# A change to a kernel

A Trainium2 kernel in Tile. Each change is traced through the code before it is run; then its result is given, and at the end why.

## The inputs

From the reference program:

~~~python
D_MODEL = 1024
BATCH = 1
SEQ = 2048
DEPTH = 1
CONV_WIDTH = D_MODEL // 2
CONV_K = 3
RWKV_WIDTH = D_MODEL - CONV_WIDTH
HEAD_SIZE = 64
RWKV_HEADS = RWKV_WIDTH // HEAD_SIZE
D_DECAY_LORA = 64
D_AAA_LORA = 64
D_GATE_LORA = 128
D_FF = -(-8 * D_MODEL // (3 * 256)) * 256
N_MOD = 6
DEEPNORM_ALPHA = (2.0 * DEPTH) ** 0.25
DEEPNORM_BETA = (8.0 * DEPTH) ** -0.25
LN_EPS = 1e-5
GN_EPS = 64e-5
N_CONV_COLS = 3 * CONV_WIDTH
N_SHIFT_COLS = 3 * RWKV_WIDTH + D_DECAY_LORA + D_AAA_LORA + D_GATE_LORA
N_IN_COLS = N_CONV_COLS + N_SHIFT_COLS
kernel_name = "hymba_conv_rwkv7_deepnorm_adaln"
_drawn_inputs = setup_inputs
def setup_inputs(seed: int = 0) -> dict:
    key = jax.random.key(seed)
    ks = jax.random.split(key, 24)
    def nrm(k, shape, scale):
        return jax.random.normal(k, shape, jnp.float32) * scale
    L, D = DEPTH, D_MODEL
    return {
        "x": nrm(ks[0], (BATCH, SEQ, D), 1.0),
        "c": nrm(ks[1], (BATCH, D), 1.0),
        "w_mod": nrm(ks[2], (L, D, N_MOD * D), 0.1 * D ** -0.5),
        "b_mod": nrm(ks[3], (L, N_MOD * D), 0.02),
        "w_in": nrm(ks[4], (L, D, N_IN_COLS), D ** -0.5),
        "conv_w": nrm(ks[5], (L, CONV_K, CONV_WIDTH), CONV_K ** -0.5),
        "mu_shift": jax.random.uniform(ks[6], (L, N_SHIFT_COLS), jnp.float32),
        "w0": jax.random.uniform(ks[7], (L, RWKV_WIDTH), jnp.float32, -5.0, -1.0),
        "w_decay_up": nrm(ks[8], (L, D_DECAY_LORA, RWKV_WIDTH), 0.1 * D_DECAY_LORA ** -0.5),
        "a0": nrm(ks[9], (L, RWKV_WIDTH), 0.1),
        "a_up": nrm(ks[10], (L, D_AAA_LORA, RWKV_WIDTH), 0.1 * D_AAA_LORA ** -0.5),
        "g_up": nrm(ks[11], (L, D_GATE_LORA, RWKV_WIDTH), D_GATE_LORA ** -0.5),
        "k_k": 0.85 + nrm(ks[12], (L, RWKV_WIDTH), 0.02),
        "k_a": 1.0 + nrm(ks[13], (L, RWKV_WIDTH), 0.02),
        "r_k": nrm(ks[14], (L, RWKV_HEADS, HEAD_SIZE), 0.1),
        "lnx_g": 1.0 + nrm(ks[15], (L, RWKV_WIDTH), 0.02),
        "lnx_b": nrm(ks[16], (L, RWKV_WIDTH), 0.02),
        "w_out": nrm(ks[17], (L, D, D), DEEPNORM_BETA * D ** -0.5),
        "ln1_g": 1.0 + nrm(ks[18], (L, D), 0.02),
        "ln1_b": nrm(ks[19], (L, D), 0.02),
        "w_ffn_in": nrm(ks[20], (L, D, 2 * D_FF), D ** -0.5),
        "w_ffn_out": nrm(ks[21], (L, D_FF, D), DEEPNORM_BETA * D_FF ** -0.5),
        "ln2_g": 1.0 + nrm(ks[22], (L, D), 0.02),
        "ln2_b": nrm(ks[23], (L, D), 0.02),
    }
def setup_inputs(seed=0):
    import zlib
    import numpy as np
    out = dict(_drawn_inputs(seed))
    spreads = {}
    factors = {'w_decay_up': 8.0,
     'a0': 7.069,
     'a_up': 7.212,
     'k_k': 32.986,
     'k_a': 8.0,
     'lnx_g': 23.344,
     'lnx_b': 24.348,
     'ln1_g': 2.793,
     'ln1_b': 2.72,
     'ln2_g': 7.95,
     'ln2_b': 8.219}
    for name, (base, spread) in spreads.items():
        noise = np.random.default_rng([zlib.crc32(name.encode()), seed]).standard_normal(out[name].shape)
        drawn = base * np.exp(spread * noise) if base else spread * noise
        out[name] = __import__('jax').numpy.asarray(drawn.astype(out[name].dtype))
    for name, factor in factors.items():
        out[name] = (out[name] * factor).astype(out[name].dtype)
    return out
~~~

## The kernel

This version passes the check below. Parts that the changes do not touch are left out, as marked.

~~~python
import collections
import functools
import itertools
import math
from contextlib import ExitStack
import concourse.bass as bass
import concourse.tile as tile
from concourse import mybir
from concourse._compat import with_exitstack
F32 = mybir.dt.float32
F32R = mybir.dt.float32r
AF = mybir.ActivationFunctionType
ALU = mybir.AluOpType
AX = mybir.AxisListType
PSUM = bass.MemoryType.PSUM
DRAM = bass.MemoryType.DRAM
P = 128
D = 1024
KT = D // P
S = 2048
DFF = 2816
FT = DFF // P
FK = FT // 2
FFS = [k + h * FK for k in range(FK) for h in range(2)]
NQ = 4
QT = S // NQ
C = 64
NC_Q = QT // C
NHP = 4
HB = 16
HT = 1024
MMB, RBB = 3, 2
ORDER = (
# ... lines 34 to 38 left out
FIRST = 8
AHEAD = 3
MOD_ACT = (0, 1)
MOD_AT = {(0, i): (2 + i,) for i in range(4)}
D_SS, D_B, D_SC, D_PQ, D_U, D_S, D_X, D_PT, D_G = 3.5, 6.0, 4.0, 34.0, 1.7, 1.85, 0.8, 12.0, 2.5
MM = 0.216
ALPHA = 2.0 ** 0.25
LN_EPS = 1e-5
GN_EPS = 64e-5
KAPPA = 0.5 * math.exp(-0.5)
V_W0, V_A0, V_KK, V_KA, V_RK, V_LG, V_LB = 0, 4, 8, 12, 16, 20, 24
V_MU = 28
V_CW = 42
V_LN1G, V_LN1B = 54, 62
V_BMOD = 70
NV = 118
K_ID, K_BLK, K_MASK, K_RST = 0, 128, 256, 512
NK = 1024
class Interleave:
    def __init__(self):
        self.now, self.tasks = 0.0, []
    def spawn(self, task):
        self.tasks.append([self.now, None, task])
    def side(self):
        for t in self.tasks:
            if t[0] <= self.now and (t[1] is None or t[1]()):
                try:
                    cost, wait, *cond = next(t[2])
                except StopIteration:
                    self.tasks.remove(t)
                    return True
                self.now += cost
                t[0], t[1] = self.now + wait, cond[0] if cond else None
                return True
        return False
    def __call__(self, stream):
        more = True
        while more or self.tasks:
            if self.side():
                continue
            cost = next(stream, 0) if more else None
            if cost == 0:
                more = False
            elif cost is not None:
                self.now += cost
            elif self.tasks and not self.side():
                self.now = min(t[0] for t in self.tasks if t[0] > self.now)
# ... lines 86 to 106 left out
):
    nc = tc.nc
    act, dve, pool, pe = nc.scalar, nc.vector, nc.gpsimd, nc.tensor
    load = nc.sync.dma_start
    const = ctx.enter_context(tc.tile_pool(name="const", bufs=1))
    dram = ctx.enter_context(tc.tile_pool(name="dram", bufs=1, space=DRAM))
    psum = ctx.enter_context(tc.tile_pool(name="psum", bufs=1, space=PSUM))
    yT = dram.tile([KT, P, S], F32, name="yT")
    h2d = dram.tile([KT, P, S], F32, name="h2d")
    xhd = dram.tile([S, D], F32, name="xhd")
    gtd = dram.tile([D], F32, name="gtd")
    fd = dram.tile([S // HT, 7, FK, P, 512], F32, name="fd")
    vecs = const.tile([P, NV], F32, name="vecs")
    load(out=vecs, in_=vec)
    cs = const.tile([P, KT], F32, name="cs")
    load(out=cs, in_=cT)
    kst = const.tile([P, NK], F32, name="kst")
    ident = kst[:, K_ID:K_ID + P]
    blk = kst[:, K_BLK:K_BLK + P]
    mask = kst[:, K_MASK:K_MASK + 2 * P]
    rst = kst[:, K_RST:K_RST + QT]
    ones = const.tile([P, P], F32, name="ones")
    dve.memset(ones, 1.0)
    nhalf = const.tile([P, 16], F32, name="nhalf")
    dve.memset(nhalf, -0.5)
    pmod = const.tile([P, 40], F32, name="pmod")
    sh1, sc1p, gt1p, sh2, sc2 = (pmod[:, 8 * i:8 * i + 8] for i in range(5))
    s_c = const.tile([P, KT], F32, name="s_c")
    th_c = const.tile([P, KT], F32, name="th_c")
# ... lines 136 to 138 left out
    def mm_tile(name):
        return psum.tile([P, 512], F32, tag="mm", name=name, bufs=MMB)
    def mod_sum(j, acc):
        for kt in range(KT):
            for n in range(2):
                ns = slice(n * 512, (n + 1) * 512)
                w = lnp.tile([P, 512], F32, tag="xr", name=f"wm{j}_{kt}_{n}", bufs=2)
                load(out=w, in_=wmod2[j - 2, kt, :, ns])
                sk = s_c[:, kt:kt + 1]
                if kt == 0:
                    act.activation(acc[:, ns], w, AF.Identity, scale=sk)
                elif n in MOD_ACT:
                    act.activation(w, w, AF.Identity, scale=sk)
                    pool.tensor_tensor(out=acc[:, ns], in0=w, in1=acc[:, ns], op=ALU.add)
                else:
                    dve.scalar_tensor_tensor(out=acc[:, ns], in0=w, scalar=sk, in1=acc[:, ns],
                                             op0=ALU.mult, op1=ALU.add)
    def mod_cols(j, acc):
        ps = mm_tile(f"psm{j}")
        for n in range(KT):
            pe.matmul(ps[:, n:n + 1], acc[:, n * P:(n + 1) * P], ones[:, 0:1], start=True, stop=True)
        dve.tensor_tensor(out=pmod[:, j * 8:j * 8 + 8], in0=ps[:, :KT],
                          in1=vecs[:, V_BMOD + j * 8:V_BMOD + j * 8 + 8], op=ALU.add)
    def mod_row(acc, bpool):
        for n in range(2):
            ns = slice(n * 512, (n + 1) * 512)
            ps = mm_tile(f"psm5_{n}")
            pe.matmul(ps, ones, acc[:, ns], start=True, stop=True)
            br = bpool.tile([1, 512], F32, tag="cg", name=f"br{n}", bufs=1)
            load(out=br, in_=rows[4, ns].unsqueeze(0))
            dve.scalar_tensor_tensor(out=br, in0=ps[0:1, :], scalar=1.0, in1=br, op0=ALU.add, op1=ALU.add)
            load(out=gtd[ns].unsqueeze(0), in_=br)
    def split(hi, lo, raw, lo_eng=None):
        act.copy(out=hi, in_=raw)
        (lo_eng or pool).tensor_sub(lo, raw, hi)
    def mm3(ps, lh, ll, rh, rl, start, stop):
        pe.matmul(ps, lh, rh, start=start, stop=False)
        pe.matmul(ps, lh, rl, start=False, stop=False)
        pe.matmul(ps, ll, rh, start=False, stop=stop)
    wp = ctx.enter_context(tc.tile_pool(name="wp", bufs=1))
    hp_ = ctx.enter_context(tc.tile_pool(name="hp", bufs=1))
    lnp = ctx.enter_context(tc.tile_pool(name="lnp", bufs=1))
    s2 = const.tile([P, 8], F32, name="s2")
    b2 = const.tile([P, 8], F32, name="b2")
    def f512(tag, name, bufs, dt=F32):
        return wp.tile([P, 512], dt, tag=tag, name=name, bufs=bufs)
    def half_weight(src, name):
        raw = f512("raw", "r" + name, 3)
        load(out=raw, in_=src)
        wh = f512("wh", "h" + name, 4, F32R)
        wl = f512("wl", "l" + name, 4, F32R)
        split(wh, wl, raw)
        return wh, wl
    def dense(mov, *tiles):
        pss = [mm_tile("d" + name) for _, name in tiles]
        for h in range(2):
            ws = [half_weight(w[:, 4 * h:4 * h + 4, :].rearrange("p k c -> p (k c)"), f"{name}_{h}")
                  for w, name in tiles]
            for k in range(4):
                kk, ks = 4 * h + k, slice(k * P, (k + 1) * P)
                for ps, (wh, wl) in zip(pss, ws):
                    for i, (l, r) in enumerate(((wh, mov[kk][0]), (wh, mov[kk][1]), (wl, mov[kk][0]))):
                        pe.matmul(ps, l[:, ks], r, start=kk == 0 and i == 0, stop=kk == KT - 1 and i == 2)
                        yield MM
        return pss
    def hpair(name):
        return [hp_.tile([P, QT], F32R, tag="hT", name=name + x, bufs=HB) for x in "hl"]
    def temp(name):
        return hp_.tile([P, 512], F32, tag="hT", name=name, bufs=HB)
    def norm_stats(z, u):
        st = lnp.tile([P, 2, 6], F32, tag="st", name="st" + u, bufs=5)
        for n in range(2):
            dve.bn_stats(out=st[:, n, :], in_=z[:, n * 512:(n + 1) * 512])
        return norm_scale(st, u)
    def norm_scale(st, u):
        mv = lnp.tile([P, 2], F32, tag="mv", name="mv" + u, bufs=2)
        dve.bn_aggr(out=mv, in_=st)
        rs = lnp.tile([P, 2], F32, tag="rs", name="rs" + u, bufs=2)
        pool.tensor_scalar(rs[:, 0:1], mv[:, 1:2], LN_EPS, None, ALU.add)
        pool.tensor_tensor(out=rs[:, 0:1], in0=rs[:, 0:1], in1=nhalf[:, 0:1], op=ALU.pow)
        dve.scalar_tensor_tensor(out=rs[:, 1:2], in0=mv[:, 0:1], scalar=-1.0, in1=rs[:, 0:1],
                                 op0=ALU.mult, op1=ALU.mult)
        return rs
    def out_proj(q, spawn):
        qs = slice(q * QT, (q + 1) * QT)
        ys = []
        for k in range(KT):
            raw = lnp.tile([P, QT], F32, tag="xr", name=f"yr{q}_{k}", bufs=2)
            load(out=raw, in_=yT[k, :, qs])
            hi, lo = hpair(f"y{q}_{k}")
            split(hi, lo, raw, dve)
            ys.append((hi, lo))
        xz = lnp.tile([P, 4, D], F32, tag="xz", name=f"xz{q}", bufs=1)
        load(out=xz, in_=x[qs, :].rearrange("(a p) d -> p a d", p=P))
        def add(n, mt):
            yield 0, 1.2
            pst = psum.tile([P, 4, P], F32, tag="rb", bufs=RBB, name=f"mtt{q}_{n}")
            for a in range(4):
                pe.transpose(pst[:, a, :], mt[:, a * P:(a + 1) * P], ident)
            xs = xz[:, :, n * P:(n + 1) * P]
            dve.scalar_tensor_tensor(out=xs, in0=xs, scalar=ALPHA, in1=pst, op0=ALU.mult, op1=ALU.add)
            yield 0.45, 0
        def norm():
            yield 0, 3.0
            for a in range(4):
# ... lines 244 to 248 left out
                hb = lnp.tile([P, KT, P], F32, tag="hb", name=f"hb{q}_{a}", bufs=1)
                yield 0, 5.0 if a else 7.0
                for n in range(2):
                    ps = psum.tile([P, 4, P], F32, tag="rb", bufs=RBB, name=f"ht{q}_{a}_{n}")
                    for i in range(4):
                        k = 4 * n + i
                        pe.transpose(ps[:, i, :], z[:, k * P:(k + 1) * P], ident)
                    for i in range(4):
                        k = 4 * n + i
# ... lines 258 to 261 left out
        for ns in ((0, 1), (2,), (3,), (4,), (5,), (6, 7)):
            pss = yield from dense(ys, *((wout[n], f"o{q}_{n}") for n in ns))
            for n, ps in zip(ns, pss):
                mt = lnp.tile([P, QT], F32, tag="mt", name=f"mt{q}_{n}", bufs=1)
# ... lines 266 to 268 left out
    with ExitStack() as ph1:
        rw = ph1.enter_context(tc.tile_pool(name="rw", bufs=1))
        dsc = ph1.enter_context(tc.tile_pool(name="dsc", bufs=1, space=DRAM))
        def first_mods():
            macc = lnp.tile([P, 4, D], F32, tag="xz", name="macc0", bufs=1)
            slots = (("ST", 2, rw), ("ST", 2, rw), ("Ns", 1, rw), ("BK", 1, rw), ("VS", 2, rw), ("VS", 2, rw),
                     ("hb", 1, lnp))
            def loads():
                for i in range(2 * KT):
                    if i < 3:
                        w = macc[:, 1 + i, :]
                    else:
                        tag, bufs, pool_ = slots[(i - 3) % len(slots)]
                        w = pool_.tile([P, KT * P], F32, tag=tag, name=f"wm0_{i}", bufs=bufs)
                    load(out=w, in_=wmod1[1 - i % 2, i // 2])
                    yield w
            left = loads()
            ws = [next(left) for _ in range(4)]
            yield
            for n in range(KT):
                ws += itertools.islice(left, max(0, FIRST - len(ws)))
                ps = mm_tile(f"psm0_{n}")
                acc = macc[:, 0, n * P:(n + 1) * P]
                for j in (1, 0):
                    w = ws.pop(0)
                    acc = macc[:, 0, n * P:(n + 1) * P] if j else rw.tile([P, P], F32, tag="Xs", name=f"acc{n}", bufs=2)
                    for kt in range(KT):
                        wk, sk = w[:, kt * P:(kt + 1) * P], s_c[:, kt:kt + 1]
                        if not (j or n % 2):
                            pe.matmul(ps[:, j:j + 1], wk, sk, start=kt == 0, stop=kt == KT - 1)
                        elif kt == 0:
                            dve.tensor_scalar(acc, wk, sk, None, ALU.mult)
                        else:
                            dve.scalar_tensor_tensor(out=acc, in0=wk, scalar=sk, in1=acc, op0=ALU.mult, op1=ALU.add)
                    if j or n % 2:
                        pe.matmul(ps[:, j:j + 1], acc, ones[:, 0:1], start=True, stop=True)
                b = vecs[:, V_BMOD + n:V_BMOD + n + 9:8]
                dve.tensor_tensor(out=sh1[:, n:n + 1], in0=ps[:, 0:1], in1=b[:, 0:1], op=ALU.add)
                dve.scalar_tensor_tensor(out=sc1p[:, n:n + 1], in0=ps[:, 1:2], scalar=1.0, in1=b[:, 1:2],
                                         op0=ALU.add, op1=ALU.add)
                if n == KT - 1:
                    late_loads()
                yield
        mods = first_mods()
        next(mods)
        omu = rw.tile([P, 14], F32, name="omu")
        dve.tensor_scalar(omu, vecs[:, V_MU:V_MU + 14], -1.0, 1.0, ALU.mult, ALU.add)
        mu = vecs[:, V_MU:V_MU + 14]
        hvec = rw.tile([P, 24], F32, name="hvec")
# ... lines 318 to 321 left out
        dve.tensor_scalar(nkk, vecs[:, V_KK:V_KK + 4], -1.0, None, ALU.mult)
        dve.tensor_scalar(kah, vecs[:, V_KA:V_KA + 4], 0.5, None, ALU.mult)
        dve.tensor_scalar(omka, vecs[:, V_KA:V_KA + 4], -0.5, 1.0, ALU.mult, ALU.add)
        k_k = vecs[:, V_KK:V_KK + 4]
        uph = rw.tile([P, 512], F32R, name="uph")
        upl = rw.tile([P, 512], F32R, name="upl")
        gu = rw.tile([P, 512], F32, name="gu")
        carry = rw.tile([P, 2, 14], F32, name="carry")
        dve.memset(carry, 0.0)
        zcar = rw.tile([P, 4, 2], F32, name="zcar")
        dve.memset(zcar, 0.0)
        Sst = [rw.tile([P, C], F32, name=f"Sst{i}") for i in range(NHP)]
        for i in range(NHP):
            pool.memset(Sst[i], 0.0)
        Az = rw.tile([P, NC_Q, 2, C], F32, name="Az")
        pool.memset(Az, 0.0)
        Rzs = [rw.tile([P, NC_Q, 2, C], F32, name=f"Rz{i}") for i in range(2)]
        for i in range(2):
            pool.memset(Rzs[i], 0.0)
        Gfs = [rw.tile([P, NC_Q, C], F32, name=f"Gf{i}") for i in range(2)]
        Gds = [dsc.tile([4, NC_Q, 32, 32], F32, name=f"Gd{i}") for i in range(2)]
        for i in range(2):
            pool.memset(Gfs[i], 0.0)
        def late_loads():
            load(out=kst, in_=cst)
            raw = f512("raw", "upraw", 3)
            load(out=raw, in_=wup)
            split(uph, upl, raw)
            load(out=gu, in_=gup)
            for i in range(2):
                load(out=Gds[i].rearrange("b c s t -> (b c s) t").rearrange("(p a) t -> p (a t)", p=P),
                     in_=Gfs[i][:, 0:4, :])
        def t2k(tag, name, bufs=1, dt=F32):
            return rw.tile([P, QT], dt, tag=tag, name=name, bufs=bufs)
        def shifted(q, ps, i, o):
            a = t2k("A", "A", 1)
            act.activation(a, ps, AF.Identity, scale=omu[:, i:i + 1])
            m = mu[:, i:i + 1]
            dve.scalar_tensor_tensor(out=o[:, 1:QT], in0=ps[:, 0:QT - 1], scalar=m, in1=a[:, 1:QT],
                                     op0=ALU.mult, op1=ALU.add)
            dve.scalar_tensor_tensor(out=o[:, 0:1], in0=carry[:, q % 2, i:i + 1], scalar=m, in1=a[:, 0:1],
                                     op0=ALU.mult, op1=ALU.add)
            act.copy(out=carry[:, 1 - q % 2, i:i + 1], in_=ps[:, QT - 1:QT])
        def c3(ap):
            return ap.rearrange("p (c t) -> p c t", t=C)
        def unit(n, q, hp, r, kx, vx, lo):
            u = f"{q}_{hp}"
            th, tl, sg = lo
            def until(what, i):
                return lambda: i < 0 or (what, i) in done
            v = vx[:, 0:QT]
            cols = slice(hp * P, (hp + 1) * P)
            psz = mm_tile("z" + u)
            mm3(psz, uph[0:64, cols], upl[0:64, cols], th[0:64, :], tl[0:64, :], True, True)
            tz = t2k("tz", "tz" + u)
            act.activation(tz, psz, AF.Tanh, bias=w0h[:, hp:hp + 1], scale=0.5)
            dve.tensor_scalar(tz, tz, 1.0, None, ALU.add)
            cum = tz
            dve.tensor_tensor_scan(cum, rst, tz, 0.0, op0=ALU.mult, op1=ALU.add)
            Pi = t2k("Pi", "Pi" + u)
            act.activation(Pi, cum, AF.Exp, scale=KAPPA)
            psa = psum.tile([P, 512], F32, tag="rb", bufs=RBB, name="a" + u)
            mm3(psa, uph[64:128, cols], upl[64:128, cols], th[64:128, :], tl[64:128, :], True, True)
            ta = t2k("ta", "ta" + u)
            act.activation(ta, psa, AF.Tanh, bias=a0h[:, hp:hp + 1], scale=0.5)
            nb = t2k("nb", "nb" + u)
            dve.tensor_scalar(nb, ta, kkh[:, hp:hp + 1], kkh[:, hp:hp + 1], ALU.mult, ALU.add)
            mk = ta
            dve.tensor_scalar(mk, ta, kah[:, hp:hp + 1], omka[:, hp:hp + 1], ALU.mult, ALU.add)
            sq = t2k("sq", "sq" + u)
            act.activation(sq, kx, AF.Square, scale=k_k[:, hp:hp + 1])
            yield 1.3, D_SS
            pss = psum.tile([P, NC_Q], F32, tag="rb", bufs=RBB, name="ss" + u)
            for c in range(NC_Q):
                for h in range(2):
                    hr = slice(h * 64, h * 64 + 64)
                    pe.matmul(pss[hr, c:c + 1], sq[hr, c * C:(c + 1) * C], ones[hr, 0:1], start=True, stop=True)
            rn2 = rw.tile([P, NC_Q], F32, tag="rn2", name="rn2" + u, bufs=3)
            dve.tensor_scalar(rn2, pss, 1e-24, None, ALU.max)
            dve.reciprocal(rn2, rn2)
            yield 1.0, 0, until("bt", n - 1)
            kP = Pi
            dve.tensor_tensor(out=kP, in0=Pi, in1=kx, op=ALU.mult)
            BK = rw.tile([P, NC_Q, 2 * C], F32, tag="BK", name="BK" + u, bufs=1)
            for h, eng in ((0, dve), (1, pool)):
                hr = slice(h * 64, h * 64 + 64)
                b0 = C * h
                k0 = C - b0
                eng.tensor_tensor(out=BK[hr, :, b0:b0 + C], in0=c3(kP[hr]), in1=c3(nb[hr]), op=ALU.mult)
                eng.tensor_tensor(out=BK[hr, :, k0:k0 + C], in0=c3(kP[hr]), in1=c3(mk[hr]), op=ALU.mult)
            rk = t2k("sq", "rk" + u)
            pool.tensor_tensor(out=rk, in0=kx, in1=mk, op=ALU.mult)
            dve.scalar_tensor_tensor(out=rk, in0=rk, scalar=vecs[:, V_RK + hp:V_RK + hp + 1], in1=r,
                                     op0=ALU.mult, op1=ALU.mult)
            yield 0, D_B
            psb = mm_tile("b" + u)
            pe.matmul(psb, blk, rk, start=True, stop=True)
            bv = t2k("bv", "bv" + u, 3)
            dve.tensor_tensor(out=bv, in0=psb, in1=v, op=ALU.mult)
            yield 0.86, 0, until("chain", n - 2)
            Pc = rw.tile([P, NC_Q, C + 1], F32, tag="Pc", name="Pc" + u, bufs=2)
            pool.memset(Pc[:, :, 0:1], 1.0)
            act.activation(Pc[:, :, 1:C + 1], c3(cum), AF.Exp, scale=-KAPPA)
            Rz = Rzs[hp % 2]
            for h in range(2):
                hr = slice(h * 64, h * 64 + 64)
                dve.scalar_tensor_tensor(out=Az[hr, :, h, :], in0=c3(kx[hr]), scalar=nkk[hr, hp:hp + 1],
                                         in1=Pc[hr, :, 0:C], op0=ALU.mult, op1=ALU.mult)
                pool.tensor_tensor(out=Rz[hr, :, h, :], in0=c3(r[hr]), in1=Pc[hr, :, 1:C + 1], op=ALU.mult)
            VS = rw.tile([P, 2, NC_Q + 1, C], F32, tag="VS", name="VS" + u, bufs=2)
            for c4 in range(NC_Q // 4):
                ps = psum.tile([P, 4, P], F32, tag="rb", bufs=RBB, name=f"pv{u}_{c4}")
                for ci in range(4):
                    c = 4 * c4 + ci
                    pe.transpose(ps[:, ci, :], vx[:, c * C:c * C + P], ident)
                act.copy(out=VS[64:128, 0, 4 * c4 + 1:4 * c4 + 5], in_=ps[64:128, :, 0:C])
                act.copy(out=VS[0:64, 1, 4 * c4:4 * c4 + 4], in_=ps[0:64, :, C:2 * C])
            done.add(("prep", n))
            yield 0.86, D_SC
            def slot(h, c):
                return NC_Q if h == 0 and c == 0 else c
            ST = rw.tile([P, NC_Q, 2, 2, C], F32, tag="ST", name="ST" + u, bufs=2)
            for c2 in range(NC_Q // 2):
                ps = psum.tile([P, 2, 2, 2, C], F32, tag="rb", bufs=RBB, name=f"sc{u}_{c2}")
                for ci in range(2):
                    c = 2 * c2 + ci
                    for i, z in enumerate((Az, Rz)):
                        pe.matmul(ps[:, ci, i].rearrange("p h t -> p (h t)"), BK[:, c, :],
                                  z[:, c].rearrange("p h t -> p (h t)"), start=True, stop=True)
                dve.tensor_tensor(
                    out=ST[:, 2 * c2:2 * c2 + 2].rearrange("p c i h t -> p c (i h t)"),
# ... lines 453 to 456 left out
            for c4 in range(NC_Q // 4):
                BT = rw.tile([P, 4, 2 * C], F32, tag="BT", name=f"BT{u}_{c4}", bufs=4)
                BTs.append(BT)
                ps = psum.tile([P, 4, P], F32, tag="rb", bufs=RBB, name=f"bt{u}_{c4}")
                for ci in range(4):
                    pe.transpose(ps[:, ci, :], BK[:, 4 * c4 + ci, :], ident)
                act.copy(out=BT, in_=ps)
                yield 0.43, 0
            done.add(("bt", n))
            yield 0, 0, until("solve", n - 1)
            Np = rw.tile([P, NC_Q, C], F32, tag="Np", name="Np" + u, bufs=1)
            for h in range(2):
                hr = slice(h * 64, h * 64 + 64)
                dve.tensor_tensor(out=Np[hr], in0=ST[hr, :, 0, h, :],
                                   in1=rn2[hr].unsqueeze(2).to_broadcast([64, NC_Q, C]), op=ALU.mult)
            for h in range(2):
                hr = slice(h * 64, h * 64 + 64)
                act.copy(out=ST[hr, :, 0, h, :], in_=Az[hr, :, h, :])
            Gf = Gfs[hp % 2]
            Nd = dsc.tile([4, NC_Q, 32, 32], F32, tag="Nd", name="Nd" + u, bufs=2)
            Gd = Gds[hp % 2]
            for b in range(4):
                p0 = b * 32
                t0 = (b % 2) * 32
                load(out=Nd[b].rearrange("c s t -> s c t"), in_=Np[p0:p0 + 32, :, t0:t0 + 32])
            Ns = rw.tile([P, 1024], F32, tag="Ns", name="Ns" + u, bufs=1)
            load(out=Ns, in_=Nd.rearrange("b c s t -> (b c) (s t)").unsqueeze(0).to_broadcast([4, 32, 1024]))
            Nv = Ns.rearrange("p (s t) -> p s t", t=32)
            pool.memset(Ns[:, 0:1024:33], 1.0)
            G = rw.tile([P, 384], F32, tag="G", name="G" + u, bufs=1)
# ... lines 487 to 489 left out
            prs = [rw.tile([P, 512], F32, tag="pr", name=f"pr{u}_{i}", bufs=2) for i in range(2)]
            def dots(*terms):
                vs = []
                for pr, (_, i0, i1) in zip(prs, terms):
                    shape = list(i0.shape)[1:]
                    v = pr[:, :math.prod(shape)]
                    v = v.rearrange("p (j k) -> p j k", k=shape[-1]) if len(shape) == 2 else \
                        v.rearrange("p (j t k) -> p j t k", k=shape[-1], t=shape[1])
                    dve.tensor_tensor(out=v, in0=i0, in1=i1, op=ALU.mult)
                    vs.append(v)
                for v, (o, _, _) in zip(vs, terms):
                    dve.tensor_reduce(out=o, in_=v, axis=AX.X, op=ALU.add)
# ... lines 502 to 505 left out
            T = rw.tile([P, 4, 16], F32, tag="T", name="T" + u, bufs=1)
# ... lines 507 to 516 left out
            GT = rw.tile([P, NC_Q, 32], F32, tag="G", name="GT" + u, bufs=1)
            dve.transpose(out=GT, in_=Gf[:, :, 0:32])
            yield 0, D_PQ
            Q = rw.tile([P, NC_Q, 32], F32, tag="pr", name="Q" + u, bufs=2)
            psq = psum.tile([P, NC_Q, 32], F32, tag="sv", name="pq" + u, bufs=1)
# ... lines 522 to 530 left out
            psg = psum.tile([P, NC_Q, 32], F32, tag="sv", name="pg" + u, bufs=1)
# ... lines 532 to 545 left out
            psY = psum.tile([P, NC_Q // 2, 2, C], F32, tag="y", name="y" + u, bufs=1)
            VUs = []
            for c in range(NC_Q):
                psX = psum.tile([P, C], F32, tag="ch", name=f"x{u}_{c}", bufs=1)
                for h in range(2):
                    pe.matmul(psX[h * 64:h * 64 + 64, :], ST[:, c, 0, h, :], VS[:, h, slot(h, c), :], start=True, stop=True)
                Xs = rw.tile([P, C], F32, tag="Xs", name=f"xs{u}_{c}", bufs=2)
                dve.tensor_copy(Xs, psX)
                VU = rw.tile([P, 2, C], F32, tag="VU", name=f"VU{u}_{c}", bufs=4)
                act.copy(out=VU[64:128, 0], in_=VS[64:128, 0, slot(0, c)])
                act.copy(out=VU[0:64, 1], in_=VS[0:64, 1, c])
                yield 0.23, D_U
                psU = psum.tile([P, C], F32, tag="ch", name=f"u{u}_{c}", bufs=1)
                for h in range(2):
                    hr = slice(h * 64, h * 64 + 64)
                    pe.matmul(psU[hr, :], Gf[hr, c, :], Xs[hr, :], start=True, stop=True)
                dve.tensor_scalar(VU[0:64, 0], psU[0:64, :], rn2[0:64, c:c + 1], None, ALU.mult)
                dve.tensor_scalar(VU[64:128, 1], psU[64:128, :], rn2[64:128, c:c + 1], None, ALU.mult)
                SP = rw.tile([P, C], F32, tag="SP", name=f"sp{u}_{c}", bufs=2)
                for h in range(2):
                    hr = slice(h * 64, h * 64 + 64)
                    act.activation(SP[hr, :], VS[hr, h, slot(h, c), :], AF.Identity, scale=Pc[hr, c, C:C + 1])
                yield 0.23, D_S
                psS = psum.tile([P, C], F32, tag="ch", name=f"s{u}_{c}", bufs=1)
                for h in range(2):
                    hr = slice(h * 64, h * 64 + 64)
                    pe.matmul(psS[hr, :], BTs[c // 4][:, c % 4, hr], VU[:, h], start=True, stop=True)
                if c < NC_Q - 1:
                    for h in range(2):
                        hr = slice(h * 64, h * 64 + 64)
                        dve.scalar_tensor_tensor(out=VS[hr, h, c + 1, :], in0=psS[hr, :], scalar=Pc[hr, c, C:C + 1],
                                                 in1=SP[hr, :], op0=ALU.mult, op1=ALU.add)
                else:
                    dve.scalar_tensor_tensor(out=Sst[hp], in0=psS, scalar=Pc[:, c, C:C + 1],
                                             in1=SP, op0=ALU.mult, op1=ALU.add)
                VUs.append(VU)
                if c % 2:
                    for h in range(2):
                        for i in range(2):
                            for cy in (c - 1, c):
                                yo = psY[cy % 2 * 64:cy % 2 * 64 + 64, c // 2, h, :]
                                if i == 0:
                                    pe.matmul(yo, ST[:, cy, 1, h, :], VUs[cy][:, h], start=True, stop=False)
                                else:
                                    pe.matmul(yo, Rz[:, cy, h, :], VS[:, h, slot(h, cy), :], start=False, stop=True)
                if c == NC_Q - 1:
                    done.add(("chain", n))
                yield 0.9 if c % 2 else 0.2, D_X
            y8 = psY.rearrange("p c h d -> p (c h) d")
            ms = rw.tile([P, NC_Q], F32, tag="ms", name="ms" + u, bufs=2)
            dve.tensor_reduce(out=ms, in_=y8, axis=AX.X, op=ALU.add)
            pool.tensor_scalar(ms, ms, -1.0 / C, None, ALU.mult)
            yc = rw.tile([P, NC_Q, C], F32, tag="yc", name="yc" + u, bufs=1)
            dve.tensor_tensor(out=yc, in0=y8, in1=ms.unsqueeze(2).to_broadcast([P, NC_Q, C]), op=ALU.add)
            ysq = rw.tile([P, NC_Q, C], F32, tag="yo", name="ysq" + u, bufs=1)
            act.activation(ysq, yc, AF.Square)
            vs = rw.tile([P, NC_Q], F32, tag="vs", name="vs" + u, bufs=2)
# ... lines 603 to 607 left out
            psT = psum.tile([P, 4, P], F32, tag="sv", name="pt" + u, bufs=1)
            for i in range(4):
                pe.transpose(psT[:, i, :], yc[:, 2 * i:2 * i + 2, :].rearrange("p h d -> p (h d)"), ident)
            yo = t2k("yo", "yo" + u)
            act.activation(yo, psT.rearrange("p c t -> p (c t)"), AF.Identity, scale=vecs[:, V_LG + hp:V_LG + hp + 1],
                           bias=vecs[:, V_LB + hp:V_LB + hp + 1])
            pool.tensor_tensor(out=yo, in0=yo, in1=bv, op=ALU.add)
            yield 0.43, D_G
            psG = psum.tile([P, 512], F32, tag="sv", name="g" + u, bufs=1)
            pe.matmul(psG, gu[:, cols], sg, start=True, stop=True)
            yg = t2k("yc", "yg" + u)
            dve.tensor_tensor(out=yg, in0=yo, in1=psG, op=ALU.mult)
            load(out=yT[4 + hp, :, q * QT:(q + 1) * QT], in_=yg)
            done.add(("tail", n))
            yield 0.86, 0
        def conv(q, g, hT):
            psc, = yield from dense(hT, (win[4 + g], f"{q}_{4 + g}"))
            cg = t2k("cg", f"cg{q}_{g}")
            act.copy(out=cg, in_=psc)
            psu, = yield from dense(hT, (win[8 + g], f"{q}_{8 + g}"))
            z = rw.tile([P, QT + 2], F32, tag="z", name=f"z{q}_{g}", bufs=1)
            pool.tensor_copy(z[:, 0:2], zcar[:, g, :])
            dve.tensor_tensor(out=z[:, 2:QT + 2], in0=cg, in1=psu, op=ALU.mult)
            pool.tensor_copy(zcar[:, g, :], z[:, QT:QT + 2])
            w = [vecs[:, V_CW + 4 * j + g:V_CW + 4 * j + g + 1] for j in range(3)]
            t = t2k("cg", f"zc{q}_{g}")
            act.activation(t, z[:, 0:QT], AF.Identity, scale=w[0])
            dve.scalar_tensor_tensor(out=t, in0=z[:, 1:QT + 1], scalar=w[1], in1=t, op0=ALU.mult, op1=ALU.add)
            dve.scalar_tensor_tensor(out=t, in0=z[:, 2:QT + 2], scalar=w[2], in1=t, op0=ALU.mult, op1=ALU.add)
            psb, = yield from dense(hT, (win[g], f"{q}_{g}"))
            dve.tensor_tensor(out=t, in0=t, in1=psb, op=ALU.mult)
            load(out=yT[g, :, q * QT:(q + 1) * QT], in_=t)
        class Inputs:
            def __init__(self, q, before=None):
                self.q, self.before, self.got = q, before, []
            def __getitem__(self, k):
                while len(self.got) <= (min(k + 1, KT - 1) if self.before else k):
                    self.make(len(self.got))
                return self.got[k]
            def make(self, k):
                q = self.q
                if self.before:
                    next(self.before)
                    xr = t2k(("tz", "Pi", "ta", "nb", "sq", "yo", "yc", "cg")[k], f"xr{q}_{k}")
                else:
                    xr = lnp.tile([P, QT], F32, tag="xr", name=f"xr{q}_{k}", bufs=2)
                load(out=xr, in_=xT[k, :, q * QT:(q + 1) * QT])
                hh, hl = hpair(f"h{q}_{k}")
                act.activation(hh, xr, AF.Identity, scale=sc1p[:, k:k + 1], bias=sh1[:, k:k + 1])
                if self.before:
                    act.activation(xr, xr, AF.Identity, scale=sc1p[:, k:k + 1], bias=sh1[:, k:k + 1])
                    pool.tensor_sub(hl, xr, hh)
                else:
                    dve.tensor_scalar(xr, xr, sc1p[:, k:k + 1], sh1[:, k:k + 1], ALU.mult, ALU.add)
                    dve.tensor_sub(hl, xr, hh)
                self.got.append((hh, hl))
        def low_rank(q, hT):
            ps, ps2 = yield from dense(hT, (win[24], f"{q}_24"), (win[25], f"{q}_25"))
            t1 = t2k("r", f"lr{q}")
            shifted(q, ps, 12, t1)
            act.activation(t1[0:64], t1[0:64], AF.Tanh)
            th = t2k("th", f"th{q}", 1, F32R)
            tl = t2k("tl", f"tl{q}", 1, F32R)
            split(th, tl, t1, dve)
            sg = t2k("sg", f"sg{q}", 2)
            shifted(q, ps2, 13, sg)
            act.activation(sg, sg, AF.Tanh, scale=0.5)
            dve.tensor_scalar(sg, sg, 0.5, 0.5, ALU.mult, ALU.add)
            return th, tl, sg
        def rkv(q, hp, hT, lo):
            n = NHP * q + hp
            u = f"{q}_{hp}"
            ps, = yield from dense(hT, (win[12 + hp], f"{q}_{12 + hp}"))
            r = t2k("r", "r" + u)
            shifted(q, ps, hp, r)
            ps, = yield from dense(hT, (win[16 + hp], f"{q}_{16 + hp}"))
            kx = t2k("k", "k" + u)
            shifted(q, ps, 4 + hp, kx)
            ps, = yield from dense(hT, (win[20 + hp], f"{q}_{20 + hp}"))
            vx = rw.tile([P, QT + C], F32, tag="v", name="v" + u, bufs=1)
            shifted(q, ps, 8 + hp, vx[:, 0:QT])
            pool.tensor_copy(vx[:, QT:QT + C], vx[:, 0:C])
            spawn(unit(n, q, hp, r, kx, vx, lo))
        def finish_mod(macc):
            for j in (2, 3, 4):
                mod_cols(j, macc[:, j - 2, :])
            mod_row(macc[:, 3, :], rw)
            dve.tensor_scalar(gt1p, gt1p, 1.0, None, ALU.add)
            dve.scalar_tensor_tensor(out=s2, in0=sc2, scalar=1.0, in1=vecs[:, V_LN1G:V_LN1G + 8],
                                     op0=ALU.add, op1=ALU.mult)
            dve.scalar_tensor_tensor(out=b2, in0=sc2, scalar=1.0, in1=vecs[:, V_LN1B:V_LN1B + 8],
                                     op0=ALU.add, op1=ALU.mult)
            dve.tensor_tensor(out=b2, in0=b2, in1=sh2, op=ALU.add)
            yield 2.5
        def stream():
            for q in range(NQ):
                hT = Inputs(q, None if q else mods)
                lo = yield from low_rank(q, hT)
                if q == 0:
                    macc = lnp.tile([P, 4, D], F32, tag="xz", name="macc1", bufs=1)
                todo = list(ORDER[q])
                while todo:
                    at = 0
                    while todo[at][0] == "u" and not ready(NHP * q + int(todo[at][1])):
                        at = next((j for j, x in enumerate(todo) if x[0] == "c"), None)
                        if at is None:
                            yield None
                            at = 0
                    kind, i = todo.pop(at)
                    i = int(i)
                    if kind == "u":
                        for j in MOD_AT.get((q, i), ()):
                            mod_sum(j, macc[:, j - 2, :])
                        yield from rkv(q, i, hT, lo)
                    elif kind == "c":
                        yield from conv(q, i, hT)
                    elif kind == "f":
                        yield from finish_mod(macc)
                    else:
                        yield from out_proj(i, spawn)
        def ready(n):
            return n == 0 or ("prep", n - 1) in done
        done = set()
        with tc.manual_schedule(engines={mybir.EngineType.PE}):
# ... lines 732 to 734 left out
    PRODS = (
# ... lines 736 to 743 left out
    def plus_minus(out, blocks, terms, eng=None):
        a, b = terms
        (eng or dve).tensor_tensor(out=out, in0=blocks[a], in1=blocks[b.lstrip("-")],
                                   op=ALU.subtract if b[0] == "-" else ALU.add)
    def combine(blocks, terms, hi, lo, out, lo_eng):
        if len(terms) == 1:
            t = blocks[terms[0]]
        else:
            t = out()
            plus_minus(t, blocks, terms)
        split(hi, lo, t, lo_eng)
        return hi, lo
    def gather(c, i, ps, t, u):
        def add(b, in0, in1, op=ALU.add):
            if (b, t) not in c:
                c[b, t] = temp(f"c{b}{u}")
            dve.tensor_tensor(out=c[b, t], in0=in0, in1=in1, op=op)
        if i in (3, 4):
            b = "22" if i == 3 else "21"
            c[b, t] = temp(f"c{b}{u}")
            act.copy(out=c[b, t], in_=ps)
        if i == 5:
            add("12", ps, c["22", t])
# ... lines 767 to 774 left out
        elif i == 6:
            add("22", ps, c["22", t])
    banks = itertools.cycle((("mm", MMB), ("rb", RBB), ("ch", 1), ("mm", MMB), ("rb", RBB), ("sv", 1),
                             ("mm", MMB), ("y", 1)))
    def bank(name):
        tag, bufs = next(banks)
        return psum.tile([P, 512], F32, tag=tag, name=name, bufs=bufs)
    with ExitStack() as ph2:
        fa = ph2.enter_context(tc.tile_pool(name="fa", bufs=1, reuse_waits="tile"))
        U = {}
        def cycle(*makers):
            it = itertools.cycle(makers)
            return lambda: next(it)()
        def moving(half):
            def operand(i, k, terms, raws, n):
                hi, lo = [fa.tile([P, 512], F32R, tag=f"h2{i}", name=f"u{x}{half}_{i}_{k}", bufs=8) for x in "hl"]
                U[half, i, k] = combine(raws, terms, hi, lo, sums, (dve, pool)[n % 2])
            def fetch(t, name, k):
                kk, n = 4 * (int(name[0]) - 1) + k, int(name[1]) - 1
                t0 = half * HT + n * 512
                load(out=t, in_=h2d[kk, :, t0:t0 + 512])
                return t
            def own():
                return fa.tile([P, 512], F32, tag="us", name=f"us{half}", bufs=1)
            names = ("12", "22", "11", "21")
            hb = lnp.tile([P, 2, 512], F32, tag="hb", name=f"bh{half}", bufs=1)
            if half == 0:
                sums = cycle(lambda: hb[:, 0, :], lambda: hb[:, 1, :], own)
                for k in range(4):
                    raws = {}
                    for b in names:
                        t = (lnp.tile([P, 512], F32, tag="xr", name=f"b{k}_{b}", bufs=2) if b == "21" else
                             fa.tile([P, 512], F32, tag="rawx", name=f"b{k}_{b}", bufs=4))
# ... lines 808 to 811 left out
            xz = lnp.tile([P, 4, D], F32, tag="xz", name="bz", bufs=1)
            slots = [xz[:, i // 2, i % 2 * 512:(i % 2 + 1) * 512] for i in range(8)] + [hb[:, 0, :], hb[:, 1, :]]
            slots += [lnp.tile([P, 512], F32, tag="xr", name=f"bx{i}", bufs=2) for i in range(2)]
# ... lines 815 to 825 left out
        def weights():
            for half in range(S // HT):
                for ff in FFS:
                    u = f"{half}_{ff}"
                    raws = {}
                    for b in ("11", "12", "22", "21"):
                        raws[b] = (f512("raw", f"w{u}_{b}", 3) if b[0] == "1" else
                                   fa.tile([P, 512], F32, tag="rawx", name=f"w{u}_{b}", bufs=4))
# ... lines 834 to 839 left out
        def ffn_in():
# ... lines 841 to 844 left out
            for half in range(S // HT):
                F = {}
# ... lines 847 to 882 left out
        def late_rows():
            rws = lnp.tile([P, 4, D], F32, tag="xz", name="rws", bufs=1)
            b2r = lnp.tile([P, D], F32, tag="hb", name="b2r", bufs=1)
            rw3.extend([rws[:, i, :] for i in range(4)] + [b2r])
            load(out=rws[:, 0, :], in_=gtd.partition_broadcast(P))
            for i in range(4):
                load(out=rw3[1 + i], in_=rows[i].partition_broadcast(P))
            pool.tensor_scalar(rws[:, 1:3, :], rws[:, 1:3, :], ALPHA, None, ALU.mult)
        def residual(c, half, b, t):
            t0, ms = half * HT + (int(b[0]) - 1) * 512 + t * P, slice((int(b[1]) - 1) * 512, int(b[1]) * 512)
            r = lnp.tile([P, 512], F32, tag="xr", name=f"r{half}_{b}_{t}", bufs=2)
            load(out=r, in_=xhd[t0:t0 + P, ms])
            (pool if half else dve).tensor_tensor(out=r, in0=r, in1=rw3[1][:, ms], op=ALU.mult)
            pool.tensor_tensor(out=r, in0=r, in1=rw3[2][:, ms], op=ALU.add)
            dve.tensor_tensor(out=c[b, t], in0=c[b, t], in1=r, op=ALU.add)
        stats = {}
        def stat(c, half, b, t):
            if (half, b[0], t) not in stats:
                stats[half, b[0], t] = lnp.tile([P, 2, 6], F32, tag="st", name=f"st{half}_{b}_{t}", bufs=5)
            dve.bn_stats(out=stats[half, b[0], t][:, int(b[1]) - 1, :], in_=c[b, t])
        def norm(c, half, a, t):
            t0 = half * HT + (int(a) - 1) * 512 + t * P
            rs = norm_scale(stats[half, a, t], f"b{half}_{a}_{t}")
            for m in range(2):
                ms = slice(m * 512, (m + 1) * 512)
                z = c.pop((f"{a}{m + 1}", t))
                act.activation(z, z, AF.Identity, scale=rs[:, 0:1], bias=rs[:, 1:2])
                dve.tensor_tensor(out=z, in0=z, in1=rw3[3][:, ms], op=ALU.mult)
                (dve if m and half == S // HT - 1 else pool).tensor_tensor(out=z, in0=z, in1=rw3[4][:, ms], op=ALU.add)
                load(out=out[0, t0:t0 + P, ms], in_=z)
        W = {}
        def weight(b, k):
            if (b, k) not in W:
                ms = slice((int(b[1]) - 1) * 512, int(b[1]) * 512)
                tag = "h2" + "147265"[len(W) // 8]
                w = W[b, k] = fa.tile([P, 512], F32, tag=tag, name=f"w{b}_{k}", bufs=8)
                load(out=w, in_=wfo[FK * (int(b[0]) - 1) + k, :, ms])
                (pool if b in ("12", "21") else dve).tensor_tensor(out=w, in0=w, in1=rw3[0][:, ms], op=ALU.mult)
            return W[b, k]
        steps = [(half, p, k) for half in range(S // HT) for p in range(7) for k in range(FK)]
        def f_loads():
            for half, p, k in steps:
                i = PRODS[p][0]
                f = fa.tile([P, 512], F32, tag="rawx", name=f"fr{half}_{i}_{k}", bufs=4)
                load(out=f, in_=fd[half, i - 1, k])
                yield f
        def w_loads():
            for _, p, k in steps:
                names = [b.lstrip("-") for b in PRODS[p][2]]
                yield {b: weight(b, k) for b in names}
        def operands():
            fs, ws, blocks = f_loads(), w_loads(), []
            got = list(itertools.islice(fs, 2))
            for half, p, k in steps:
# ... lines 937 to 940 left out
                fh = fa.tile([P, 512], F32R, tag="h23", name="fh" + u, bufs=8)
                fl = fa.tile([P, 512], F32R, tag="h23", name="fl" + u, bufs=8)
                split(fh, fl, f, dve)
                t = None
                if len(terms) == 2:
                    t = (lnp.tile([P, 512], F32, tag="mt", name="ws" + u, bufs=1) if k % 2 else
                         fa.tile([P, 512], F32, tag="us", name="ws" + u, bufs=1))
# ... lines 948 to 953 left out
            def stream2():
                yield from out_proj(NQ - 1, run.spawn)
                yield from ffn_in()
            run(stream2())
        c, M, later = ({}, {}), {}, collections.deque()
        for n, (half, p, k) in enumerate(steps):
# ... lines 960 to 962 left out
            if k == 0:
                M[i] = [psum.tile([P, 512], F32, tag=tag, name=f"o{half}_{i}_{t}", bufs=bufs) for t, (tag, bufs) in
# ... lines 965 to 989 left out
    def c(a):
        return np.ascontiguousarray(a)
# ... lines 992 to 1022 left out
        win=c(w_in.reshape(KT, P, -1, P).transpose(2, 1, 0, 3)),
        wup=c(np.concatenate([inp["w_decay_up"][0], inp["a_up"][0]], axis=0)),
        gup=c(inp["g_up"][0]),
# ... lines 1026 to 1032 left out
_OUTS = [((1, S, D), "float32")]
def kernel(**inputs):
# ... lines 1035 to 1041 left out
    for name, a in _arrays(inputs).items():
        arrays[f"in_{name}_dram"] = a
        args.append(nc.dram_tensor(f"in_{name}_dram", a.shape, _mybir.dt.from_np(a.dtype), kind="ExternalInput").ap())
    for i, (shape, dtype) in enumerate(_OUTS):
        dt = _mybir.dt.from_np(_np.dtype(dtype))
        args.append(nc.dram_tensor(f"out_{i}_dram", shape, dt, kind="ExternalOutput").ap())
# ... lines 1048 to 1050 left out
    got = tuple(r.results[0][f"out_{i}_dram"] for i in range(len(_OUTS)))
    return got[0]
~~~

## The check

Each version is built for the chip and then run in the instruction-level simulator with its race detector on. The run must end, and the outputs must be finite and agree with the reference within bounds. A version can fail by a data race, a semaphore race, a deadlock, NaN or inf, wrong values, a read of memory that it has not written, or a refusal by the build. The simulator fills memory that was never written with NaN and refuses most reads of bytes that still belong to an earlier tile. Tile gives a tile its slot at its first write; tiles of one tag take their slots in the order in which the code first writes them, while other ready work may be reordered; a deadlock over slots is found when the kernel is built. The race detector takes semaphore waits and drains, with what follows from them, as order. Queue order serves between TensorE's matmuls and transposes, except in the row-tile case below; on another engine it does not order a compute instruction's write after an earlier compute instruction's read, whatever the distance. It also counts as data races, when nothing orders them, two engines on one PSUM bank and 32-partition quadrant, reads included; two matmuls from different row tiles of one tiling mode into one bank and quadrant; and two Pool instructions in which different Q7 cores both read or both write the same 16 partitions, the cores being counted from each operand's start partition. A wait on an engine's compute instruction covers its earlier compute instructions. Most reads of SBUF or PSUM bytes last written under another tensor's name are refused, padding included.

## Change 1, to the kernel above

~~~diff
--- before.py
+++ after.py
@@ -325,7 +325,9 @@
         k_k = vecs[:, V_KK:V_KK + 4]
         uph = rw.tile([P, 512], F32R, name="uph")
         upl = rw.tile([P, 512], F32R, name="upl")
-        gu = rw.tile([P, 512], F32, name="gu")
+        guh = rw.tile([P, 512], F32R, name="guh")
+        gul = rw.tile([P, 512], F32R, name="gul")
+        blkr = rw.tile([P, P], F32R, name="blkr")
         carry = rw.tile([P, 2, 14], F32, name="carry")
         dve.memset(carry, 0.0)
         zcar = rw.tile([P, 4, 2], F32, name="zcar")
@@ -347,7 +349,10 @@
             raw = f512("raw", "upraw", 3)
             load(out=raw, in_=wup)
             split(uph, upl, raw)
-            load(out=gu, in_=gup)
+            raw = f512("raw", "guraw", 3)
+            load(out=raw, in_=gup)
+            split(guh, gul, raw)
+            act.copy(out=blkr, in_=blk)
             for i in range(2):
                 load(out=Gds[i].rearrange("b c s t -> (b c s) t").rearrange("(p a) t -> p (a t)", p=P),
                      in_=Gfs[i][:, 0:4, :])
@@ -366,7 +371,7 @@
             return ap.rearrange("p (c t) -> p c t", t=C)
         def unit(n, q, hp, r, kx, vx, lo):
             u = f"{q}_{hp}"
-            th, tl, sg = lo
+            th, tl, sgh, sgl = lo
             def until(what, i):
                 return lambda: i < 0 or (what, i) in done
             v = vx[:, 0:QT]
@@ -413,12 +418,15 @@
             pool.tensor_tensor(out=rk, in0=kx, in1=mk, op=ALU.mult)
             dve.scalar_tensor_tensor(out=rk, in0=rk, scalar=vecs[:, V_RK + hp:V_RK + hp + 1], in1=r,
                                      op0=ALU.mult, op1=ALU.mult)
+            rkh, rkl = (t2k("rk" + x, "rk" + x + u, 1, F32R) for x in "hl")
+            split(rkh, rkl, rk)
             yield 0, D_B
             psb = mm_tile("b" + u)
-            pe.matmul(psb, blk, rk, start=True, stop=True)
+            pe.matmul(psb, blkr, rkh, start=True, stop=False)
+            pe.matmul(psb, blkr, rkl, start=False, stop=True)
             bv = t2k("bv", "bv" + u, 3)
             dve.tensor_tensor(out=bv, in0=psb, in1=v, op=ALU.mult)
-            yield 0.86, 0, until("chain", n - 2)
+            yield 0.43, 0, until("chain", n - 2)
             Pc = rw.tile([P, NC_Q, C + 1], F32, tag="Pc", name="Pc" + u, bufs=2)
             pool.memset(Pc[:, :, 0:1], 1.0)
             act.activation(Pc[:, :, 1:C + 1], c3(cum), AF.Exp, scale=-KAPPA)
@@ -614,12 +622,12 @@
             pool.tensor_tensor(out=yo, in0=yo, in1=bv, op=ALU.add)
             yield 0.43, D_G
             psG = psum.tile([P, 512], F32, tag="sv", name="g" + u, bufs=1)
-            pe.matmul(psG, gu[:, cols], sg, start=True, stop=True)
+            mm3(psG, guh[:, cols], gul[:, cols], sgh, sgl, True, True)
             yg = t2k("yc", "yg" + u)
             dve.tensor_tensor(out=yg, in0=yo, in1=psG, op=ALU.mult)
             load(out=yT[4 + hp, :, q * QT:(q + 1) * QT], in_=yg)
             done.add(("tail", n))
-            yield 0.86, 0
+            yield 0.65, 0
         def conv(q, g, hT):
             psc, = yield from dense(hT, (win[4 + g], f"{q}_{4 + g}"))
             cg = t2k("cg", f"cg{q}_{g}")
@@ -669,11 +677,13 @@
             th = t2k("th", f"th{q}", 1, F32R)
             tl = t2k("tl", f"tl{q}", 1, F32R)
             split(th, tl, t1, dve)
-            sg = t2k("sg", f"sg{q}", 2)
+            sg = t2k("k", f"sg{q}")
             shifted(q, ps2, 13, sg)
             act.activation(sg, sg, AF.Tanh, scale=0.5)
-            dve.tensor_scalar(sg, sg, 0.5, 0.5, ALU.mult, ALU.add)
-            return th, tl, sg
+            pool.tensor_scalar(sg, sg, 0.5, 0.5, ALU.mult, ALU.add)
+            sgh, sgl = (t2k("sg" + x, f"sg{x}{q}", 2, F32R) for x in "hl")
+            split(sgh, sgl, sg)
+            return th, tl, sgh, sgl
         def rkv(q, hp, hT, lo):
             n = NHP * q + hp
             u = f"{q}_{hp}"
~~~

### Trace

1. The diff, hunk by hunk.
 - Setup: `gu` (F32 [P,512]) goes; `guh`, `gul` (F32R [P,512]) and `blkr` (F32R [P,P]) come, all in pool `rw` with bufs 1.
 - `late_loads`: `gup` now lands in a `raw` tile `guraw` and is split; `act.copy(out=blkr, in_=blk)` is added.
 - `unit` head: `lo` unpacks into four names.
 - `unit`, bonus: new tags `rkh`, `rkl` (one slot each); two matmuls into `psb` in place of one.
 - `unit`, gate: `mm3` into `psG`, PSUM tag `sv`.
 - `low_rank`: `sg` moves from its own tag with 2 slots to tag `k` with 1; its affine goes to Pool; tags `sgh`, `sgl` come with 2 slots each.

2. Setup operands: who writes `guh`, `gul`, `blkr` before the first read? `split(guh, gul, raw)` writes all 512 columns of the first two, and `act.copy(out=blkr, in_=blk)` all 128 of the third. `blk` is `kst[:, 128:256]`, loaded by `load(out=kst, in_=cst)` at the head of the same function. `late_loads` runs when `n == KT - 1` in `first_mods`, that is, while hT[6] is fetched inside the first `low_rank`. The first unit is spawned later, so every reader follows its writer.

3. Could the second `raw` tile jam the three slots of tag `raw`? The first `dense` takes two raws for h=0 and two for h=1, then come `upraw` and `guraw`. Each is consumed by one `act.copy` and one Pool subtract, neither of which waits on a later raw. The rotation moves on.

4. Return shape: `return th, tl, sgh, sgl` meets `th, tl, sgh, sgl = lo` in `unit`, and `rkv` passes `lo` through untouched. The arity agrees.

5. Bonus matmuls: `psb` is one full bank. The first has start=True, stop=False; the second start=False, stop=True; both cover K=128 and 512 columns. No other start falls between them in this bank, since the tile is whole-bank. All operands are F32R. The Trainium skill's PSUM page has the first matmul clear the bits and the second accumulate, which is the intended sum. Numerically, `rk` is kept as hi plus lo; `blk` is copied into F32R once, and its values sit in an unprinted array, though its name and use suggest a block mask.

6. Gate matmuls: `mm3(psG, guh[:, cols], gul[:, cols], sgh, sgl, True, True)` gives three products, start only on the first and stop only on the last. The lhs slices are 128 columns wide and K is 128. `psG` is 512 fp32 columns, one bank.

7. Pool operands: `pool.tensor_scalar(sg, ...)` and the subtracts in `split` touch only SBUF tiles: `sg`, `rk`, `raw` and their hi and lo tiles. No PSUM reaches Pool.

8. Tag `k` with one slot: does `sg` for q+1 overwrite a `kx` that is still needed? `kx` of the last unit is read up to the `Az` build, shortly before `done.add(("prep", n))`. Tile holds the new tile's first write until the old accessors finish. `t1` already waits in the same manner on tag `r`, whose last reader is the `Rz` build beside it. What changes is that `ps2` now also waits in its mm bank, so two of three mm banks can be held until prep. Whether a two-column dense could then stand ahead of `psb` in PE order depends on ORDER, which is left out. This is left as a possibility only.

9. Space: growth is guh+gul−gu = 2048, blkr = 512, rkh+rkl = 4096, sgh+sgl−sg = 8192−4096 = 4096. The sum is 10,752 bytes per partition. That is not small, so the total is added up from the printed tiles.

10. Pools outside `rw`:
 - const: 480+32+4096+512+64+160+32+32+32+32 = 5472.
 - wp: raw 6144, wh 8192, wl 8192 = 22,528.
 - hp: 16×2048 = 32,768.
 - lnp: xr 4096, st 320, mv 64, rs 64, xz 16,384, hb 4096, mt 2048 = 27,072.
 - Sum 87,840.

11. Pool `rw` before the change:
 - omu 64, hvec 96, uph/upl 4096, gu 2048, carry 128, zcar 32, Sst 1024, Az 4096, Rz 8192, Gf 4096 = 23,872.
 - A, tz, Pi, ta, nb, sq 12,288; rn2 96; BK 4096; bv 6144; Pc 4160; VS 9216; ST 16,384; BT 8192 = 60,576.
 - Np 2048, Ns 4096, G 1536, pr 4096, T 256, Xs 1024 (the 512-byte `acc` sizes it), VU 2048, SP 512, ms 64, vs 64 = 15,744.
 - yc, yo, cg 6144; z 2080; r, k 4096; v 2304; th, tl 4096; sg 4096 = 22,816.
 - Sum 123,008; unseen lines can only add.

12. Old total: 87,840 + 123,008 = 210,848. The Trainium skill's SBUF page gives 224 KiB active less 16 KiB of DMA descriptor scratch, about 208 KiB usable, which is 212,992. The old kernel fits with some 2144 bytes over.

13. Is the limit really that low for this build? Phase 2 offers a cross-check. Pool `fa` shows tags h21 to h27 at 8 slots of 2048 (114,688), rawx 8192 and us 2048, so 124,928. With 87,840 that makes 212,768, which is 224 bytes under 212,992. The passing kernel is thus sized right up to 208 KiB in its other phase, and nothing printed exceeds it.

14. New total in phase 1: 210,848 + 10,752 = 221,600, over 212,992 by 8608 bytes. `ph1` keeps `rw` open for the whole phase, while const, wp, hp and lnp stay open around it, so none of these overlap in address. No tag other than `sg` and tile `gu` was released, and both are already subtracted. The pool cannot be placed.

15. Forecast: space ranks first, because it is met at build on every schedule, ahead of the possible mm-bank wait of step 8. The remaining doubt is whether the allocator's usable size is as the skill states; the raw 224 KiB would have held 221,600. The build should refuse the kernel for lack of SBUF.

Verdict before the run: the build refuses it (chance of passing: 13 in 100).

### Result

The version was refused by the build.

~~~text
ValueError: Not enough space for pool "rw" with 130.625 kb per partition, max_allocated=0 in MemoryType.SB. There was 122.0625 kb per partition left
  Pool allocated at kernel.py:270
  line 1059, in kernel: kernel_body(tc, *args)
~~~

## Trying a fix

Step 14 found it, with a limit 160 bytes too high. Pool "rw" asks 130.625 kb, the trace's 133,760 bytes; 122.0625 kb, or 124,992, were left. The repair must shed 8768 bytes while keeping every hi/lo product, so the splits move to per-unit tiles in dead or short-lived slots.

~~~diff
--- before.py
+++ after.py
@@ -326,6 +326,5 @@
         uph = rw.tile([P, 512], F32R, name="uph")
         upl = rw.tile([P, 512], F32R, name="upl")
-        guh = rw.tile([P, 512], F32R, name="guh")
-        gul = rw.tile([P, 512], F32R, name="gul")
+        gu = rw.tile([P, 512], F32, name="gu")
         blkr = rw.tile([P, P], F32R, name="blkr")
         carry = rw.tile([P, 2, 14], F32, name="carry")
@@ -350,7 +349,5 @@
             load(out=raw, in_=wup)
             split(uph, upl, raw)
-            raw = f512("raw", "guraw", 3)
-            load(out=raw, in_=gup)
-            split(guh, gul, raw)
+            load(out=gu, in_=gup)
             act.copy(out=blkr, in_=blk)
             for i in range(2):
@@ -372,5 +369,5 @@
         def unit(n, q, hp, r, kx, vx, lo):
             u = f"{q}_{hp}"
-            th, tl, sgh, sgl = lo
+            th, tl, sg = lo
             def until(what, i):
                 return lambda: i < 0 or (what, i) in done
@@ -419,6 +416,7 @@
             dve.scalar_tensor_tensor(out=rk, in0=rk, scalar=vecs[:, V_RK + hp:V_RK + hp + 1], in1=r,
                                      op0=ALU.mult, op1=ALU.mult)
-            rkh, rkl = (t2k("rk" + x, "rk" + x + u, 1, F32R) for x in "hl")
-            split(rkh, rkl, rk)
+            rkh = t2k("Pi", "rkh" + u, 1, F32R)
+            rkl = t2k("nb", "rkl" + u, 1, F32R)
+            split(rkh, rkl, rk, dve)
             yield 0, D_B
             psb = mm_tile("b" + u)
@@ -623,5 +621,11 @@
             yield 0.43, D_G
             psG = psum.tile([P, 512], F32, tag="sv", name="g" + u, bufs=1)
-            mm3(psG, guh[:, cols], gul[:, cols], sgh, sgl, True, True)
+            guh = rw.tile([P, P], F32R, tag="guh", name="guh" + u, bufs=1)
+            gul = rw.tile([P, P], F32R, tag="gul", name="gul" + u, bufs=1)
+            split(guh, gul, gu[:, cols])
+            sgh = f512("wh", "sgh" + u, 4, F32R)
+            sgl = f512("wl", "sgl" + u, 4, F32R)
+            split(sgh, sgl, sg)
+            mm3(psG, guh, gul, sgh, sgl, True, True)
             yg = t2k("yc", "yg" + u)
             dve.tensor_tensor(out=yg, in0=yo, in1=psG, op=ALU.mult)
@@ -678,11 +682,9 @@
             tl = t2k("tl", f"tl{q}", 1, F32R)
             split(th, tl, t1, dve)
-            sg = t2k("k", f"sg{q}")
+            sg = t2k("sg", f"sg{q}", 2)
             shifted(q, ps2, 13, sg)
             act.activation(sg, sg, AF.Tanh, scale=0.5)
             pool.tensor_scalar(sg, sg, 0.5, 0.5, ALU.mult, ALU.add)
-            sgh, sgl = (t2k("sg" + x, f"sg{x}{q}", 2, F32R) for x in "hl")
-            split(sgh, sgl, sg)
-            return th, tl, sgh, sgl
+            return th, tl, sg
         def rkv(q, hp, hT, lo):
             n = NHP * q + hp
~~~

Pool `rw` drops 4096 bytes for `rk`, 4096 for `sg` and 1024 net for `gu`, to 124,544, which leaves 448. `rkh` and `rkl` follow the last printed reads of `Pi` and `nb`. The `wh` and `wl` borrowers are written and read between two yields, with at most two unfinished `dense` tiles per tag. Slot deadlock, hidden readers and the error bound remain the risks. Chance of passing: 80 in 100.

The patched version passed the check.

The run confirms the space cure: with 9,216 bytes gone from `rw`, the build places the pool, and no slot deadlock or wrong value followed. The patched version was not run on a chip. It cures the fault and keeps both bonus products and all three gate products. It gives up the one-time split of `gu`, the once-per-quarter split of `sg` and the private slots: `rkh` and `rkl` now hold `Pi` and `nb` until `psb`. No run tested a single hunk alone.

## Why change 1 failed

A pool's size follows from its tags, slots and largest tiles, not from the order of the instructions, so no schedule can help: the pool must fit the space left beside the pools that stay open. The rule comes from the message, the sizes from the code. Before the change `rw` fitted with 1,984 bytes spare, because `gu` was kept only once, `sg` had one F32 tag of two slots, and neither `rk` nor `blk` had F32R copies.

On a chip. The build refuses this version, so no program exists and nothing reaches a chip.

The trace in hindsight. The forecast was right. Steps 9 and 11 decided it, and they hold: 123,008 + 10,752 is exactly the message's size.

Step 12, "some 2144 bytes over", is false: 124,992 less 123,008 is 1,984. Step 14, "by 8608 bytes", is false: the excess is 8,768. Both carry the limit of 212,992; with the 87,840 of step 10 the message implies 212,832. Step 13, "224 bytes under", becomes 64 by the message's figure.

The result settles step 15's doubt about raw 224 KiB. Step 8, "What changes is that `ps2` now also waits in its mm bank", is false. In `shifted` both calls use tag `A`, which has one slot. The copy from `ps2` already waited there until the first call had read `a`, and that read waited for tag `r` in order to write `t1`. What the change adds is a wait for the readers of `kx` as well. Whether that added wait could jam was not run; the patched version puts `sg` back on its own tag.

To carry over. When a change adds tiles under new tags, or enlarges a tag's largest tile or its slot count, add the growth, counted per tag as largest tile times slots, to the total of all pools open together. Compare that total with the usable limit, about 208 KiB per partition by the skill page.
